# Rework of the output tail (normalisation split between VectorE, ScalarE and GpSimd, PSUM bank rotation, extent of the in-order schedule) and of the first blocks' weight-chunk sizes

A Trainium2 kernel in Tile, reviewed for correctness before it was run.

## The reference

~~~python
import math
import jax, jax.numpy as jnp
from jax import lax
import numpy as np
D_MODEL = 4096
BATCH = 1
SEQ = 256
DEPTH = 1
MIX_WIDTH = 2 * D_MODEL
D_SSM = MIX_WIDTH // 2
SSM_HEADDIM = 64
SSM_HEADS = D_SSM // SSM_HEADDIM
SSM_GROUPS = 8
SSM_HEADS_PER_GROUP = SSM_HEADS // SSM_GROUPS
SSM_STATE = 128
SSM_CHUNK = 128
D_XBC = D_SSM + 2 * SSM_GROUPS * SSM_STATE
D_LRU = MIX_WIDTH - D_SSM
LRU_BLOCK = 256
LRU_HEADS = D_LRU // LRU_BLOCK
LRU_C = 8.0
CONV_WIDTH = 4
NORM_EPS = 1e-5
DEEPNORM_ALPHA = (2.0 * DEPTH) ** 0.25
DEEPNORM_BETA = (8.0 * DEPTH) ** -0.25
SPLIT_SIZES = (D_SSM, D_XBC, SSM_HEADS, D_LRU, D_LRU)
SPLIT_POINTS = tuple(int(v) for v in np.cumsum(SPLIT_SIZES)[:-1])
D_IN_PROJ = sum(SPLIT_SIZES)
kernel_name = "hymba_style_ssd_rglru_deepnorm"
def _causal_depthwise_conv(u, w, b):
    ch = u.shape[-1]
    y = lax.conv_general_dilated(
        u, w[:, None, :].astype(u.dtype), window_strides=(1,),
        padding=[(w.shape[0] - 1, 0)],
        dimension_numbers=("NWC", "WIO", "NWC"), feature_group_count=ch)
    return y + b.astype(u.dtype)
def _segsum(a):
    t = a.shape[-1]
    a_rep = jnp.broadcast_to(a[..., None], a.shape + (t,))
    strict = jnp.tril(jnp.ones((t, t), dtype=bool), -1)
    seg = jnp.cumsum(jnp.where(strict, a_rep, 0.0), axis=-2)
    lower = jnp.tril(jnp.ones((t, t), dtype=bool))
    return jnp.where(lower, seg, -jnp.inf)
def _ssd_chunked(xh, dt, a, bm, cm):
    bsz, s = xh.shape[0], xh.shape[1]
    nc = s // SSM_CHUNK
    g, r, p, n = SSM_GROUPS, SSM_HEADS_PER_GROUP, SSM_HEADDIM, SSM_STATE
    x = (xh * dt[..., None]).reshape(bsz, nc, SSM_CHUNK, g, r, p)
    a_dt = (dt * a).reshape(bsz, nc, SSM_CHUNK, g, r).transpose(0, 3, 4, 1, 2)
    bm = bm.reshape(bsz, nc, SSM_CHUNK, g, n)
    cm = cm.reshape(bsz, nc, SSM_CHUNK, g, n)
    a_cs = jnp.cumsum(a_dt, axis=-1)
    lmat = jnp.exp(_segsum(a_dt))
    cb = jnp.einsum("bclgn,bcsgn->bgcls", cm, bm)
    y_diag = jnp.einsum("bgcls,bgrcls,bcsgrp->bclgrp", cb, lmat, x)
    decay_states = jnp.exp(a_cs[..., -1:] - a_cs)
    states = jnp.einsum("bclgn,bgrcl,bclgrp->bcgrpn", bm, decay_states, x)
    chunk_tot = jnp.pad(a_cs[..., -1], [(0, 0), (0, 0), (0, 0), (1, 0)])
    decay_chunk = jnp.exp(_segsum(chunk_tot))
    states = jnp.concatenate([jnp.zeros_like(states[:, :1]), states], axis=1)
    prev_states = jnp.einsum("bgrzc,bcgrpn->bzgrpn", decay_chunk, states)[:, :-1]
    y_off = jnp.einsum("bclgn,bcgrpn,bgrcl->bclgrp", cm, prev_states, jnp.exp(a_cs))
    return (y_diag + y_off).reshape(bsz, s, g, r, p)
def _lin_combine(c1, c2):
    a1, b1 = c1
    a2, b2 = c2
    return (a1 * a2, a2 * b1 + b2)
def _hybrid_layer(x, w_in, ssd_conv_w, ssd_conv_b, ssd_dt_bias, ssd_a_log, ssd_d,
                  ssd_norm_w, lru_conv_w, lru_conv_b, lru_wa, lru_ba, lru_wx, lru_bx,
                  lru_lambda, w_out, ln_g, ln_b):
    dtype = x.dtype
    bsz, s, _ = x.shape
    f32 = jnp.float32
    proj = x @ w_in.astype(dtype)
    z, xbc, dt_raw, lx, lg = jnp.split(proj, SPLIT_POINTS, axis=-1)
    xbc = jax.nn.silu(_causal_depthwise_conv(xbc, ssd_conv_w, ssd_conv_b))
    xs, bm, cm = jnp.split(xbc, (D_SSM, D_SSM + SSM_GROUPS * SSM_STATE), axis=-1)
    g, r = SSM_GROUPS, SSM_HEADS_PER_GROUP
    xs_h = xs.astype(f32).reshape(bsz, s, g, r, SSM_HEADDIM)
    bm = bm.astype(f32).reshape(bsz, s, g, SSM_STATE)
    cm = cm.astype(f32).reshape(bsz, s, g, SSM_STATE)
    dt = jax.nn.softplus(dt_raw.astype(f32) + ssd_dt_bias.astype(f32)).reshape(bsz, s, g, r)
    a = -jnp.exp(ssd_a_log.astype(f32)).reshape(g, r)
    y = _ssd_chunked(xs_h, dt, a, bm, cm) + ssd_d.astype(f32).reshape(g, r)[..., None] * xs_h
    y = y.reshape(bsz, s, D_SSM) * jax.nn.silu(z.astype(f32))
    yg = y.reshape(bsz, s, SSM_GROUPS, D_SSM // SSM_GROUPS)
    yg = yg * lax.rsqrt(jnp.mean(yg * yg, axis=-1, keepdims=True) + NORM_EPS)
    ssd_out = (yg.reshape(bsz, s, D_SSM) * ssd_norm_w.astype(f32)).astype(dtype)
    u = _causal_depthwise_conv(lx, lru_conv_w, lru_conv_b)
    ub = u.reshape(bsz, s, LRU_HEADS, LRU_BLOCK)
    gate_r = jax.nn.sigmoid(jnp.einsum("bshi,hij->bshj", ub, lru_wa.astype(dtype)) + lru_ba.astype(dtype))
    gate_i = jax.nn.sigmoid(jnp.einsum("bshi,hij->bshj", ub, lru_wx.astype(dtype)) + lru_bx.astype(dtype))
    gate_r = gate_r.reshape(bsz, s, D_LRU).astype(f32)
    gate_i = gate_i.reshape(bsz, s, D_LRU).astype(f32)
    log_a = -LRU_C * jax.nn.softplus(-lru_lambda.astype(f32)) * gate_r
    a_t = jnp.exp(log_a)
    b_t = jnp.sqrt(-jnp.expm1(2.0 * log_a)) * (gate_i * u.astype(f32))
    _, h = lax.associative_scan(_lin_combine, (a_t, b_t), axis=1)
    lru_out = (h * jax.nn.silu(lg.astype(f32))).astype(dtype)
    mix = jnp.concatenate([ssd_out, lru_out], axis=-1)
    res = (DEEPNORM_ALPHA * x + mix @ w_out.astype(dtype)).astype(f32)
    mu = jnp.mean(res, axis=-1, keepdims=True)
    var = jnp.mean(jnp.square(res - mu), axis=-1, keepdims=True)
    out = (res - mu) * lax.rsqrt(var + NORM_EPS) * ln_g.astype(f32) + ln_b.astype(f32)
    return out.astype(dtype)
def setup_inputs(seed: int = 0) -> dict:
    key = jax.random.key(seed)
    ks = jax.random.split(key, 20)
    f32 = jnp.float32
    L = DEPTH
    x = jax.random.normal(ks[0], (BATCH, SEQ, D_MODEL), f32)
    w_in = jax.random.normal(ks[1], (L, D_MODEL, D_IN_PROJ), f32) * D_MODEL ** -0.5
    ssd_conv_w = jax.random.normal(ks[2], (L, CONV_WIDTH, D_XBC), f32) * CONV_WIDTH ** -0.5
    ssd_conv_b = jax.random.normal(ks[3], (L, D_XBC), f32) * 0.01
    dt0 = jnp.exp(jax.random.uniform(ks[4], (L, SSM_HEADS), f32)
                  * (math.log(0.1) - math.log(0.001)) + math.log(0.001))
    ssd_dt_bias = dt0 + jnp.log(-jnp.expm1(-dt0))
    ssd_a_log = jnp.log(jax.random.uniform(ks[5], (L, SSM_HEADS), f32, 1.0, 16.0))
    ssd_d = 1.0 + 0.01 * jax.random.normal(ks[6], (L, SSM_HEADS), f32)
    ssd_norm_w = 1.0 + 0.01 * jax.random.normal(ks[7], (L, D_SSM), f32)
    lru_conv_w = jax.random.normal(ks[8], (L, CONV_WIDTH, D_LRU), f32) * CONV_WIDTH ** -0.5
    lru_conv_b = jax.random.normal(ks[9], (L, D_LRU), f32) * 0.01
    lru_wa = jax.random.normal(ks[10], (L, LRU_HEADS, LRU_BLOCK, LRU_BLOCK), f32) * LRU_BLOCK ** -0.5
    lru_ba = jax.random.normal(ks[11], (L, LRU_HEADS, LRU_BLOCK), f32) * 0.01
    lru_wx = jax.random.normal(ks[12], (L, LRU_HEADS, LRU_BLOCK, LRU_BLOCK), f32) * LRU_BLOCK ** -0.5
    lru_bx = jax.random.normal(ks[13], (L, LRU_HEADS, LRU_BLOCK), f32) * 0.01
    a_c = jax.random.uniform(ks[14], (L, D_LRU), f32, 0.9, 0.999)
    a_base = a_c ** (1.0 / LRU_C)
    lru_lambda = jnp.log(a_base) - jnp.log1p(-a_base)
    w_out = jax.random.normal(ks[15], (L, MIX_WIDTH, D_MODEL), f32) * (MIX_WIDTH ** -0.5) * DEEPNORM_BETA
    ln_g = 1.0 + 0.01 * jax.random.normal(ks[16], (L, D_MODEL), f32)
    ln_b = 0.01 * jax.random.normal(ks[17], (L, D_MODEL), f32)
    return {"x": x, "w_in": w_in, "ssd_conv_w": ssd_conv_w, "ssd_conv_b": ssd_conv_b,
            "ssd_dt_bias": ssd_dt_bias, "ssd_a_log": ssd_a_log, "ssd_d": ssd_d,
            "ssd_norm_w": ssd_norm_w, "lru_conv_w": lru_conv_w, "lru_conv_b": lru_conv_b,
            "lru_wa": lru_wa, "lru_ba": lru_ba, "lru_wx": lru_wx, "lru_bx": lru_bx,
            "lru_lambda": lru_lambda, "w_out": w_out, "ln_g": ln_g, "ln_b": ln_b}
def reference(x, w_in, ssd_conv_w, ssd_conv_b, ssd_dt_bias, ssd_a_log, ssd_d, ssd_norm_w,
              lru_conv_w, lru_conv_b, lru_wa, lru_ba, lru_wx, lru_bx, lru_lambda,
              w_out, ln_g, ln_b):
    h = x
    for layer in range(DEPTH):
        h = _hybrid_layer(h, w_in[layer], ssd_conv_w[layer], ssd_conv_b[layer],
                          ssd_dt_bias[layer], ssd_a_log[layer], ssd_d[layer],
                          ssd_norm_w[layer], lru_conv_w[layer], lru_conv_b[layer],
                          lru_wa[layer], lru_ba[layer], lru_wx[layer], lru_bx[layer],
                          lru_lambda[layer], w_out[layer], ln_g[layer], ln_b[layer])
    return h
_first_inputs = setup_inputs
def setup_inputs(seed=0):
    import zlib
    import numpy as np
    out = dict(_first_inputs(seed))
    spreads = {}
    factors = {'ssd_conv_b': 8.0,
     'ssd_d': 200.0,
     'ssd_norm_w': 200.0,
     'lru_conv_b': 165.912,
     'lru_ba': 200.0,
     'lru_bx': 200.0,
     'ln_g': 189.288,
     'ln_b': 188.553,
     'lru_wa': 49.992,
     'lru_wx': 28.64,
     'lru_lambda': 40.864,
     'ssd_dt_bias': 6.036,
     'ssd_a_log': 6.057,
     'lru_conv_w': 8.0}
    for name, (base, spread) in spreads.items():
        noise = np.random.default_rng([zlib.crc32(name.encode()), seed]).standard_normal(out[name].shape)
        drawn = base * np.exp(spread * noise) if base else spread * noise
        out[name] = __import__('jax').numpy.asarray(drawn.astype(out[name].dtype))
    for name, factor in factors.items():
        out[name] = (out[name] * factor).astype(out[name].dtype)
    return out
_narrow_inputs = setup_inputs
def setup_inputs(seed=0):
    out = dict(_narrow_inputs(seed))
    wider = {'ssd_dt_bias': 12.0,
     'ssd_a_log': 12.0,
     'ssd_d': 6.11,
     'ssd_norm_w': 6.41,
     'ln_g': 6.46,
     'ln_b': 6.46}
    for name, times in wider.items():
        mean = out[name].mean()
        out[name] = (mean + times * (out[name] - mean)).astype(out[name].dtype)
    return out
_drawn_inputs = setup_inputs
def setup_inputs(seed=0):
    import zlib
    import numpy as np
    out = dict(_drawn_inputs(seed))
    spreads = {}
    factors = {}
    for name, (base, spread) in spreads.items():
        noise = np.random.default_rng([zlib.crc32(name.encode()), seed]).standard_normal(out[name].shape)
        drawn = base * np.exp(spread * noise) if base else spread * noise
        out[name] = __import__('jax').numpy.asarray(drawn.astype(out[name].dtype))
    for name, factor in factors.items():
        out[name] = (out[name] * factor).astype(out[name].dtype)
    return out
~~~

## The kernel before

This version passed the check below.

Parts that the change does not touch are left out, as marked.

~~~python
import contextlib
import math
import concourse.bass as bass
import concourse.tile as tile
from concourse import mybir
F32 = mybir.dt.float32
F32R = mybir.dt.float32r
I32 = mybir.dt.int32
AF = mybir.ActivationFunctionType
ALU = mybir.AluOpType
P = 128
D = 4096
S = 256
KT = D // P
NP = KT // 2
SP = (2, 4, 6, 8, 10, 12)
EPS = 1e-5
ALPHA = 2.0 ** 0.25
LAG = 3
ON_ACT = ((2, 4, 6), (3, 6))
Z0, X0, B0, C0, DT0, LX0, LG0 = 0, 4096, 8192, 9216, 10240, 10304, 14400
LCW, LCB, LBA, LBX, LLAM, SCW, SCB, SNW, MSK, NPK = 0, 128, 160, 192, 224, 256, 448, 496, 528, 534
def body(tc, xT, x, wl, ws, wz, wd, wc, wq, wg, pk, hv, ln_g, ln_b, out):
    nc = tc.nc
    act, dve, pe, pool, dma = nc.scalar, nc.vector, nc.tensor, nc.gpsimd, nc.sync.dma_start
    stack = contextlib.ExitStack()
    with stack:
        ent = stack.enter_context
        con = ent(tc.tile_pool(name="con", bufs=1))
        ap = ent(tc.tile_pool(name="ap", bufs=1))
        wp = ent(tc.tile_pool(name="wp", bufs=1))
        wk_cm = tc.tile_pool(name="wk", bufs=1)
        wk = wk_cm.__enter__()
        ps = ent(tc.tile_pool(name="ps", bufs=1, space=bass.MemoryType.PSUM))
        dram = ent(tc.tile_pool(name="dram", bufs=1, space=bass.MemoryType.DRAM))
        def bank(i, shape=(P, 512), name="acc"):
            return ps.tile(list(shape), F32, name=name, tag=f"b{i}", bufs=1)
        class Small:
            banks, n = (4, 5, 6, 7), 0
            def tile(self, shape, dtype=F32, name="mp"):
                self.n += 1
                return bank(self.banks[self.n % len(self.banks)], shape, name)
        mp = Small()
        pkt = con.tile([P, NPK], F32, name="pkt")
        hvt = con.tile([P, 3, 64], F32, name="hvt")
        ident = con.tile([P, P], F32, name="ident")
        mler = con.tile([P, P], F32R, name="mler")
        mgtr = con.tile([P, P], F32R, name="mgtr")
        mle = mler.bitcast(F32)
        mhalf = con.tile([P, 2], F32, name="mhalf")
        c8 = con.tile([P, 32], F32, name="c8")
        nc8 = con.tile([P, 32], F32, name="nc8")
        dt = con.tile([P, 2, 64], F32, name="dt")
        adh = con.tile([P, 2, 64], F32R, name="adh")
        adl = con.tile([P, 2, 64], F32R, name="adl")
        dec = con.tile([P, 64], F32, name="dec")
        ea = con.tile([P, 64], F32, name="ea")
        na = con.tile([P, 64], F32, name="na")
        def load_consts():
# ... lines 60 to 62 left out
        def make_masks():
            pool.memset(ident, 0.0)
            mle0, mgt = t2k("mle0", [P, P]), t2k("mgt0", [P, P])
            pool.memset(mle0, 1.0)
            pool.memset(mgt, 1.0)
            pool.memset(mhalf, -0.5)
            pool.affine_select(out=ident, in_=ident, compare_op=ALU.not_equal, fill=1.0, base=0,
                               pattern=[[-1, P]], channel_multiplier=1)
            pool.affine_select(out=mle0, in_=mle0, compare_op=ALU.is_ge, fill=0.0, base=0,
                               pattern=[[1, P]], channel_multiplier=-1)
            pool.affine_select(out=mgt, in_=mgt, compare_op=ALU.is_gt, fill=0.0, base=0,
                               pattern=[[-1, P]], channel_multiplier=1)
            act.copy(mler, mle0)
            act.copy(mgtr, mgt)
        def exp_small(dst, src, n):
            xc, k, r = t2k("ex", [P, n]), t2k("ek", [P, n]), t2k("er", [P, n])
# ... lines 79 to 83 left out
            dve.scalar_tensor_tensor(out=r, in0=k, scalar=2.12194440054690583e-4, in1=r, op0=ALU.mult, op1=ALU.add)
            act.activation(r, r, AF.Exp, scale=0.25)
            yield
            dve.tensor_tensor(out=r, in0=r, in1=r, op=ALU.mult)
# ... lines 88 to 92 left out
            yield
        def softplus(dst, src, n, scale):
            def t(nm):
                return t2k(nm, [P, n])
# ... lines 97 to 108 left out
            dve.tensor_tensor(out=q, in0=q, in1=z, op=ALU.mult)
            dve.tensor_scalar(ax, src, scale, 0.0, op0=ALU.mult, op1=ALU.max)
            dve.tensor_tensor(out=dst, in0=ax, in1=q, op=ALU.add)
            yield
        pend = []
        def tick():
            for g in list(pend):
                if g not in pend:
                    continue
                try:
                    next(g)
                except StopIteration:
                    pend.remove(g)
# ... lines 122 to 129 left out
        def rawtile(shape=(P, 4, 512), name="raw"):
            return wp.tile(list(shape), F32, name=name, tag="raw", bufs=3)
        def hitile(shape=(P, 4, 512)):
            return wp.tile(list(shape), F32R, name="hi", tag="hi", bufs=3)
        def lotile(shape=(P, 4, 512)):
            return wp.tile(list(shape), F32R, name="lo", tag="lo", bufs=3)
        def rest(lo, raw, hi):
            dve.tensor_tensor(out=lo, in0=raw, in1=hi.bitcast(F32), op=ALU.subtract)
        def split(raw):
            hi, lo = hitile(raw.shape), lotile(raw.shape)
            act.copy(hi, raw)
            rest(lo, raw, hi)
            return hi, lo
        A = [None] * NP
        def newpair(p):
            A[p] = ap.tile([P, 8 if p in SP else 4, 2, P], F32R, name="A", tag=f"A{p}", bufs=1)
        def split_a(p, s0, raw):
            n = raw.shape[1]
            act.copy(A[p][:, s0:s0 + n, 0, :], raw)
            dve.tensor_tensor(out=A[p][:, s0:s0 + n, 1, :], in0=raw, in1=A[p][:, s0:s0 + n, 0, :].bitcast(F32),
                              op=ALU.subtract)
        def mtile(shape, dtype=F32, name="ma"):
            return wk.tile(shape, dtype, name=name, tag=tags[1], bufs=tags[2])
        def load_pair(src):
            xr = mtile([P, 4, P])
            pool.dma_start(out=xr.rearrange("p a s -> p (a s)"), in_=src)
            return xr
        def build(p, xr):
# ... lines 158 to 166 left out
        def three(a, p, slot, hi, lo, start, stop):
            sh, sl = A[p][:, slot, 0, :], A[p][:, slot, 1, :]
            pe.matmul(a, lhsT=sh, rhs=hi, start=start, stop=False)
            pe.matmul(a, lhsT=sh, rhs=lo, start=False, stop=False)
            pe.matmul(a, lhsT=sl, rhs=hi, start=False, stop=stop)
        tags = [10, "ma", 3]
        held = []
# ... lines 174 to 177 left out
        def drain():
            while held:
                ops, mm, after = held.pop()
                mm(ops)
                if after is not None:
                    after()
                tick()
        def cblock(chunks, banks, after, hook=None, sizes=(4,) * 8, only=None):
            accs = []
            jobs = []
            k0 = 0
            for n in sizes:
                def prep(k0=k0, n=n):
                    raw = rawtile([P, n, 512]) if n > 1 else t2k("w0", [P, 1, 512])
                    dma(raw, chunks[k0 // 4][:, k0 % 4:k0 % 4 + n, :])
                    if only is not None:
                        only(k0, n)
                    return split(raw)
                def mm(ops, k0=k0, n=n):
                    hi, lo = ops
                    if not accs:
                        accs.extend(bank(i) for i in banks)
                    for k in range(n):
                        kt = k0 + k
# ... lines 202 to 204 left out
                        if kt % 2:
                            if hook is not None:
                                hook(kt // 2)
                            if k < n - 1:
# ... lines 209 to 215 left out
        def sblock(quads, begin, after, hook=None):
            b = {}
            final = [False]
            def get(i):
                if i not in b:
# ... lines 221 to 223 left out
            for p in range(NP):
# ... lines 225 to 238 left out
                def mm(ops, p=p):
# ... lines 240 to 249 left out
                    else:
                        hd, ld, ht, lt = ops
                        for nb, slot, h, l, i in ((1, 0, hd, ld, 0), (3, 7, hd, ld, 1), (2, 2, hd, ld, 2),
# ... lines 253 to 256 left out
                            if nb == 2:
                                tick()
                    if hook is not None:
                        hook(p)
                    if p == SP[-1]:
                        start(begin(b, final))
                def done():
                    final[0] = True
                    if after is not None:
                        after()
                unit(prep, mm, done if p == NP - 1 else None)
        def t2k(nm, shape=None, dtype=F32):
            return wk.tile(shape or [P, 2, S], dtype, name=nm, tag="t", bufs=tags[0])
        def stage(a):
            us = [t2k("us", [P, 512]) for _ in range(2)]
            for sb in range(2):
                act.copy(us[sb], a[sb])
            return us
        def turn(us, c0):
            p = mp.tile([P, 2, S], F32, name="mp")
            for c in range(2):
                for sb in range(2):
                    pe.transpose(out=p[:, c, sb * P:(sb + 1) * P], in_=us[sb][:, c0 + c * P:c0 + (c + 1) * P],
                                 identity=ident)
            return p
        def conv(u, wbase, bbase, stride, chans):
            y = t2k("cv")
            for c in range(2):
                ct = chans[c]
                w = lambda j: pkt[:, wbase + j * stride + ct:wbase + j * stride + ct + 1]
                act.activation(y[:, c, :], u[:, c, :], AF.Identity, bias=pkt[:, bbase + ct:bbase + ct + 1],
                               scale=w(3))
            yield
            for c in range(2):
# ... lines 291 to 298 left out
        def gen_l(h, a):
# ... lines 300 to 310 left out
            uh, ul = t2k("uh", None, F32R), t2k("ul", None, F32R)
            act.copy(uh, u)
            dve.tensor_tensor(out=ul, in0=u, in1=uh.bitcast(F32), op=ALU.subtract)
            yield
            gh = wk.tile([P, 2, 2, 256], F32R, name="gh", tag="y", bufs=1)
            for g in range(2):
                act.copy(gh[:, g], graw[g])
            gl = []
            for g in range(2):
                q = wk.tile([P, 2, 256], F32R, name="gl", tag="bc", bufs=2)
# ... lines 321 to 324 left out
            for g in range(2):
                p = mp.tile([P, 2, 256], F32, name="mp")
                for j in range(2):
                    sl = slice(j * P, (j + 1) * P)
                    for i in range(2):
                        pe.matmul(p[:, j, :], lhsT=gh[:, g, i, sl], rhs=uh[:, i, :], start=(i == 0), stop=False)
                        pe.matmul(p[:, j, :], lhsT=gh[:, g, i, sl], rhs=ul[:, i, :], start=False, stop=False)
                        pe.matmul(p[:, j, :], lhsT=gl[g][:, i, sl], rhs=uh[:, i, :], start=False, stop=(i == 1))
                ps.append(p)
                yield
# ... lines 335 to 346 left out
            if h == 0:
                while not ready:
                    next(pre)
            at, th = t2k("at"), t2k("th")
            for j in range(2):
                o = 2 * h + j
                act.activation(at[:, j, :], r[:, j, :], AF.Exp, scale=nc8[:, o:o + 1])
                act.activation(th[:, j, :], r[:, j, :], AF.Tanh, scale=c8[:, o:o + 1])
            yield
            dve.tensor_tensor(out=r, in0=at, in1=at, op=ALU.mult)
            yield
            dve.scalar_tensor_tensor(out=th, in0=r, scalar=1.0, in1=th, op0=ALU.add, op1=ALU.mult)
            act.activation(th, th, AF.Sqrt, scale=2.0 ** 40)
            yield
            dve.scalar_tensor_tensor(out=gi, in0=th, scalar=2.0 ** -20, in1=gi, op0=ALU.mult, op1=ALU.mult)
# ... lines 362 to 366 left out
            yield
            pool.dma_start(out=mixd[1, h], in_=hh)
            yield
        ready = []
        mixd = dram.tile([2, NP, P, 2, S], F32, name="mixd")
        def gen_pre():
# ... lines 373 to 377 left out
            dve.tensor_scalar(c8, c8, 8.0, None, op0=ALU.mult)
            ready.append(True)
            yield
            yield from exp_small(na, hvt[:, 1, :], 64)
# ... lines 382 to 396 left out
        def gen_dt(a):
            t = t2k("dtc", [P, S])
            av = a.rearrange("p (b h s) -> p b h s", b=2, h=2)
            tv = t.rearrange("p (b s) -> p b s", b=2)
            act.copy(tv, av[:, :, 1, :])
            dve.tensor_tensor(out=tv, in0=av[:, :, 0, :], in1=tv, op=ALU.add)
            yield
            yield
            p = mp.tile([P, 2, P], F32, name="mp")
            for c in range(2):
                pe.transpose(out=p[:, c, :], in_=t[:, c * P:(c + 1) * P], identity=ident)
            raw = t2k("dtr", [P, 2, 64])
            rl = t2k("dtl", [P, 2, 64])
            act.copy(rl, p[:, :, 64:128])
            dve.tensor_tensor(out=raw, in0=p[:, :, 0:64], in1=rl, op=ALU.add)
            dve.tensor_tensor(out=raw, in0=raw, in1=hvt[:, 0, :].unsqueeze(1).broadcast_to([P, 2, 64]), op=ALU.add)
# ... lines 413 to 415 left out
            dve.scalar_tensor_tensor(out=raw, in0=dt, scalar=-1.0, in1=na.unsqueeze(1).broadcast_to([P, 2, 64]),
                                     op0=ALU.mult, op1=ALU.mult)
            dve.tensor_scalar(raw, raw, -1e36, None, op0=ALU.max)
            act.copy(adh, raw)
            dve.tensor_tensor(out=adl, in0=raw, in1=adh.bitcast(F32), op=ALU.subtract)
            for _ in range(3):
                yield
            p = mp.tile([P, 2, 64], F32, name="mp")
            for i, (m, c) in enumerate(((mgtr, 0), (mler, 1))):
                pe.matmul(p[:, i, :], lhsT=m, rhs=adh[:, c, :], start=True, stop=False)
                pe.matmul(p[:, i, :], lhsT=m, rhs=adl[:, c, :], start=False, stop=True)
            act.activation(dec, p[:, 0, :], AF.Exp)
            act.activation(ea, p[:, 1, :], AF.Exp)
            yield
        def dt_part(k0, st):
            if k0 == 0:
                mp.banks = (4, 5, 6)
                st["a"] = bank(7, name="mp")
            if k0 % 8 == 0:
                st["raw"] = mtile([P, 8, 64], name="dtw")
                dma(st["raw"], wd[k0 // 8])
            if k0 % 4 == 0:
                st["w"] = w = wk.tile([P, 4, 2, 64], F32R, name="dts", tag="dts", bufs=1)
                r = st["raw"][:, k0 % 8:k0 % 8 + 4, :]
                act.copy(w[:, :, 0, :], r)
                dve.tensor_tensor(out=w[:, :, 1, :], in0=r, in1=w[:, :, 0, :].bitcast(F32), op=ALU.subtract)
            for kt in (k0, k0 + 1):
                pe.matmul(st["a"], lhsT=st["w"][:, kt % 4, :, :].rearrange("p a b -> p (a b)"),
                          rhs=A[kt // 2][:, kt % 2 * 2:kt % 2 * 2 + 2, :, :].rearrange("p a b s -> p (a b s)"),
                          start=(kt == 0), stop=(kt == KT - 1))
        dts = {}
        def begin_dt():
            if "g" not in dts:
                dts["g"] = start(gen_dt(dts["a"]))
                mp.banks = (4, 5, 6, 7)
        def begin_l15(a):
            begin_l(15)(a)
            begin_dt()
        pre = gen_pre()
        first = (1,) * 6 + (2,) * 5 + (4,) * 4
        j0 = cblock(wl[0], (0, 1), begin_l(0), sizes=first, only=load_x)
        j1 = cblock(wl[1], (2, 3), begin_l(1), sizes=first)
        run(j for q in zip(j0, j1) for j in q)
        for h in range(2, 16):
            run(cblock(wl[h], (h % 2 * 2, h % 2 * 2 + 1), begin_l(h) if h < 15 else begin_l15,
                       hook=(lambda p: dt_part(2 * p, dts)) if h == 15 else None))
        bcs = {}
        def gen_bc(g, us, c0):
            for _ in range(8 if c0 else 1):
                yield
            u = turn(us, c0)
            yield
            y = yield from conv(u, SCW, SCB, 48, (32 + g, 40 + g))
            bc = wk.tile([P, 2, S], F32, name="bc", tag="bc", bufs=2)
            act.activation(bc, y, AF.Silu)
            yield
            p = mp.tile([P, 3, P], F32, name="mp")
            pe.transpose(out=p[:, 2, :], in_=bc[:, 0, 0:P], identity=ident)
            for c in range(2):
                sl = slice(c * P, (c + 1) * P)
                pe.matmul(p[:, c, :], lhsT=bc[:, 0, sl], rhs=bc[:, 1, sl], start=True, stop=True)
            btm = wk.tile([P, P], F32, name="btm", tag="btm", bufs=2)
            act.copy(btm, p[:, 2, :])
            cbm = wk.tile([P, 2, P], F32, name="cbm", tag="cbm", bufs=2)
            dve.tensor_tensor(out=cbm, in0=p[:, 0:2, :], in1=mle.unsqueeze(1).broadcast_to([P, 2, P]), op=ALU.mult)
            bcs[g] = (bc, btm, cbm)
            yield
        def gen_x(g, xb, us, c0, y):
            h0 = 8 * g + 4 * xb
            for _ in range(8 if c0 else 1):
                yield
            u = turn(us, c0)
            yield
            ct = 4 * g + 2 * xb
            xc = yield from conv(u, SCW, SCB, 48, (ct, ct + 1))
            act.activation(xc, xc, AF.Silu)
            yield
            xtp = mp.tile([P, 2, 2, P], F32, name="mp")
            for c in range(2):
                for i in range(2):
                    pe.transpose(out=xtp[:, c, i, :], in_=xc[:, i, c * P:(c + 1) * P], identity=ident)
            yield
            flush(dts["g"])
            while g not in bcs:
                yield
            bc, btm, cbm = bcs[g]
# ... lines 502 to 516 left out
            for c in range(2):
# ... lines 518 to 524 left out
                sp = mp.tile([P, 4, P], F32, name="mp")
                fl = lambda t: t.rearrange("p a b -> p (a b)")
                pe.matmul(fl(sp), lhsT=mgtr, rhs=fl(rh), start=True, stop=False)
                pe.matmul(fl(sp), lhsT=mgtr, rhs=fl(rl), start=False, stop=True)
                L = t2k("L", [P, 4, P])
                act.activation(L, sp, AF.Exp)
# ... lines 531 to 534 left out
            yp = mp.tile([P, 2, 4, 64], F32, name="mp")
            sp = mp.tile([P, 2, 256], F32, name="mp")
            for c in range(2):
                for i in range(4):
                    pe.matmul(yp[:, c, i, :], lhsT=ml[c][:, i, :], rhs=xdt[:, c, i, :], start=True, stop=True)
            pe.matmul(sp[:, 0, :], lhsT=btm, rhs=xd.rearrange("p h d -> p (h d)"), start=True, stop=True)
            st = t2k("st", [P, 256])
            act.copy(st, sp[:, 0, :])
            yield
            pe.matmul(sp[:, 1, :], lhsT=bc[:, 1, P:2 * P], rhs=st, start=True, stop=True)
            dve.tensor_tensor(out=ys, in0=yp, in1=ys, op=ALU.add)
            yo = t2k("yo", [P, 4, 64])
# ... lines 547 to 550 left out
        def gen_z(g, a, y):
# ... lines 552 to 557 left out
            ss = wk.tile([P, 2], F32, name="ss", tag="ss", bufs=2)
            rs = wk.tile([P, 2], F32, name="rs", tag="rs", bufs=2)
# ... lines 560 to 563 left out
            dve.tensor_scalar(ss, ss, 1.0 / 512, EPS, op0=ALU.mult, op1=ALU.add)
            pool.tensor_tensor(out=rs, in0=ss, in1=mhalf, op=ALU.pow)
            yield
            for sb in range(2):
                yf = y[:, sb].rearrange("p a b -> p (a b)")
                dve.tensor_scalar(yf, yf, rs[:, sb:sb + 1], None, op0=ALU.mult)
            yield
            yield
            for sb in range(2):
                yf = y[:, sb].rearrange("p a b -> p (a b)")
                p = mp.tile([P, 4, P], F32, name="mp")
                for i in range(4):
                    pe.transpose(out=p[:, i, :], in_=yf[:, i * P:(i + 1) * P], identity=ident)
                raw = t2k("mr", [P, 4, P])
                dve.tensor_tensor(out=raw, in0=p,
                                  in1=pkt[:, SNW + 4 * g:SNW + 4 * g + 4].unsqueeze(2).broadcast_to([P, 4, P]),
                                  op=ALU.mult)
                for q in range(2):
                    pool.dma_start(out=mixd[0, 2 * g + q][:, :, sb * P:(sb + 1) * P], in_=raw[:, 2 * q:2 * q + 2, :])
                yield
        xg, ys, zg = {g: [] for g in range(8)}, {}, [None]
        def ytile(g):
            if g not in ys:
                ys[g] = wk.tile([P, 2, 2, 256], F32, name="y", tag="y", bufs=1)
# ... lines 588 to 618 left out
        spill = dram.tile([8, 2, P, 512], F32, name="spill")
        def gen_combos(half):
            def load(i):
                return load_pair(mixd[half, SP[i]].rearrange("p k s -> p (k s)"))
            nx = load(0)
            for _ in range(4):
# ... lines 625 to 632 left out
        def gen_reload():
            for r in range(8):
# ... lines 635 to 637 left out
                yield
        def xloads(rs):
            xa = []
            for sb, r in rs:
                xa.append(t2k("xa", [P, 512]))
                pool.dma_start(out=xa[-1], in_=x[r, sb])
            return xa
        def gen_o1(r, a):
            xa = xloads(((0, r), (1, r)))
            yield
            for sb in range(2):
                dve.scalar_tensor_tensor(out=xa[sb], in0=xa[sb], scalar=ALPHA, in1=a[sb],
                                         op0=ALU.mult, op1=ALU.add)
                pool.dma_start(out=spill[r, sb], in_=xa[sb])
                yield
        def add(out, i0, i1):
            dve.tensor_tensor(out=out, in0=i0, in1=i1, op=ALU.add)
        def sums(b, dst, scale, tile):
            def onto(d, v):
                if scale is None:
                    add(d, d, v)
                else:
                    dve.scalar_tensor_tensor(out=d, in0=d, scalar=scale, in1=v, op0=ALU.mult, op1=ALU.add)
            u, v = tile("u"), tile("v")
            act.copy(v, b[1])
            onto(dst[0], v)
            add(u, v, b[6])
# ... lines 665 to 674 left out
        def gen_s1(j, b, final):
            xa = xloads(((0, 2 * j), (0, 2 * j + 1), (1, 2 * j), (1, 2 * j + 1)))
            yield
            yield from sums(b, xa, ALPHA, lambda nm: t2k(nm, [P, 512]))
            while not final[0]:
                yield
            for i, nb in ((0, 2), (2, 4), (1, 3), (3, 8)):
                add(xa[i], xa[i], b[nb])
                pool.dma_start(out=spill[2 * j + i % 2, i // 2], in_=xa[i])
            yield
        run(cblock(wc[0], (0, 1), lambda a: start(gen_o1(0, a)),
                   hook=lambda p: start(gen_combos(1)) if p == 0 else None))
        in_order = tc.manual_schedule(engines={mybir.EngineType.DVE, mybir.EngineType.Activation})
        in_order.__enter__()
        mp.banks = (6, 7)
        run(cblock(wc[1], (4, 5), lambda a: start(gen_o1(1, a))))
        def to_ssd(p):
# ... lines 692 to 695 left out
            build(p, ma.pop(p))
        fin = rg = R = Q = st = at = None
        def end_lru():
            nonlocal wk, fin, rg, st
            for q in list(pend):
                flush(q)
            wk_cm.__exit__(None, None, None)
            fin = wk = ent(tc.tile_pool(name="fin", bufs=1))
            tags[:] = 4, "t", 4
            rg = fin.tile([P, 2, D], F32, name="rg")
            st = fin.tile([P, 2, 8, 6], F32, name="bst", tag="bst", bufs=1)
# ... lines 707 to 709 left out
        def gen_rows():
# ... lines 711 to 713 left out
            at0 = t2k("at0", [P, 4, 32])
            pool.memset(at0, 0.0)
            pool.memset(at0[:, :, 3:5], 1.0)
            for t in at:
                act.copy(t, at0)
            for q in range(2):
                G = t2k("G", [P, 512])
                pool.memset(G, 0.0)
                for j in range(4):
                    sl = slice(j * 1024 + q * 512, j * 1024 + q * 512 + 512)
                    dma(G[32 * j:32 * j + 3, :], ln_g[sl].partition_broadcast(3))
                    dma(G[32 * j + 3:32 * j + 6, :], ln_b[sl].partition_broadcast(3))
                yield
                yield
                gh, gl = t2k("Gh", [P, 512], F32R), t2k("Gl", [P, 512])
                act.copy(gh, G)
                dve.tensor_tensor(out=gl, in0=G, in1=gh.bitcast(F32), op=ALU.subtract)
                dve.tensor_scalar(gl, gl, pkt[:, MSK + 1:MSK + 2], None, op0=ALU.mult)
# ... lines 732 to 734 left out
        def part(sb, r):
            return rg[:, sb, r * 512:(r + 1) * 512]
        def reload(r, sb):
            pool.dma_start(out=part(sb, r), in_=spill[r, sb])
        def gcol(r):
            gc = t2k("gc", [P, 512])
            pool.dma_start(out=gc, in_=ln_g[r * 512:(r + 1) * 512].partition_broadcast(P))
            return gc
        def evac2(r, sb, a, gc):
# ... lines 744 to 747 left out
            yield
            dve.tensor_tensor(out=d, in0=d, in1=gc, op=ALU.mult)
            yield
        def gen_o2(r, a):
            gc = gcol(r)
            for sb in range(2):
                yield from evac2(r, sb, a[sb], gc)
        def gen_s2(j, b, final):
            rs = [(sb, r) for sb in range(2) for r in (2 * j, 2 * j + 1)]
            dst = [part(sb, r) for sb, r in rs]
            yield from sums(b, dst, None, lambda nm: t2k(nm, [P, 512]))
            gc = [gcol(2 * j), gcol(2 * j + 1)]
            while not final[0]:
                yield
            for i, nb in ((0, 2), (2, 4), (1, 3), (3, 8)):
                add(dst[i], dst[i], b[nb])
            yield
            for i, (sb, r) in enumerate(rs):
                dve.bn_stats(out=st[:, sb, r, :], in_=dst[i])
                dve.tensor_tensor(out=dst[i], in0=dst[i], in1=gc[i % 2], op=ALU.mult)
                yield
        def finish(sb, a, gc):
            def col(nm, n=1, dtype=F32):
                return fin.tile([P, n], dtype, name=nm, tag=nm, bufs=2)
            ev = evac2(7, sb, a, gc)
            next(ev)
            next(ev)
            ag, rs, m = col("ag", 2), col("lrs"), col("lm")
            dve.bn_aggr(out=ag, in_=st[:, sb].rearrange("p a b -> p (a b)"))
            dve.tensor_scalar(rs, ag[:, 1:2], EPS, None, op0=ALU.add)
            pool.tensor_tensor(out=rs, in0=rs, in1=mhalf[:, 0:1], op=ALU.pow)
            next(ev)
            t = at[sb]
            dve.scalar_tensor_tensor(out=t[:, :, 0:2], in0=ag[:, 0:1].unsqueeze(2).broadcast_to([P, 4, 2]),
                                     scalar=-1.0, in1=rs.unsqueeze(2).broadcast_to([P, 4, 2]),
                                     op0=ALU.mult, op1=ALU.mult)
            dve.scalar_tensor_tensor(out=m, in0=ag[:, 0:1], scalar=-1.0, in1=rs, op0=ALU.mult, op1=ALU.mult)
            dve.tensor_tensor(out=t[:, :, 2], in0=m.broadcast_to([P, 4]), in1=t[:, :, 0].bitcast(F32),
                              op=ALU.subtract)
            dg = t2k("dg", [P, P])
            dve.tensor_scalar(dg, ident, rs, None, op0=ALU.mult)
            yield
            p = mp.tile([P, P], F32, name="mp")
            pe.transpose(out=p, in_=at[sb].rearrange("p a b -> p (a b)").bitcast(F32), identity=ident)
            A6 = []
            for j in range(4):
                A6.append(Q[:, (4 * sb + j) * P:(4 * sb + j + 1) * P])
                if j == 0:
                    dve.tensor_scalar(A6[j], p, pkt[:, MSK + 2 + j:MSK + 3 + j], None, op0=ALU.mult)
                else:
                    act.activation(A6[j], p, AF.Copy, scale=pkt[:, MSK + 2 + j:MSK + 3 + j])
            yield
            for q in range(8):
                sl = slice(q * 512, (q + 1) * 512)
                p = mp.tile([P, 512], F32, name="mp")
                on_act = q in ON_ACT[sb]
                pe.matmul(p, lhsT=A6[q // 2], rhs=R[:, (q % 2) * 512:(q % 2) * 512 + 512], start=True,
                          stop=not on_act)
                if on_act:
                    pe.matmul(p, lhsT=dg, rhs=rg[:, sb, sl], start=False, stop=True)
                    act.copy(rg[:, sb, sl], p)
                else:
                    dve.scalar_tensor_tensor(out=rg[:, sb, sl], in0=rg[:, sb, sl], scalar=rs, in1=p,
                                             op0=ALU.mult, op1=ALU.add)
                dma(out[sb * P:(sb + 1) * P, sl], rg[:, sb, sl])
                if q % 2:
                    yield
        def first2(p):
            if p == 0:
                start(gen_combos(0))
                start(gen_reload())
        run(cblock(wc[2], (4, 5), lambda a: start(gen_o2(0, a)), hook=first2))
        run(cblock(wc[3], (0, 6), lambda a: start(gen_o2(1, a))))
        for j in (1, 2):
            sblock(wq[2 + j], lambda b, f, j=j: gen_s2(j, b, f), None)
        run(cblock(wc[4], (4, 5), lambda a: start(gen_o2(6, a)), hook=lambda p: start(gen_rows()) if p == 4 else None))
        in_order.__exit__(None, None, None)
        kept, tail = {}, {}
        def half(sb, ch):
            hi, lo = kept[ch]
            for k in range(4):
                kt = ch * 4 + k
                three(tail[sb], kt // 2, kt % 2 * 2 + sb, hi[:, k, :], lo[:, k, :], kt == 0, kt == KT - 1)
        def tail_job(ch):
            def prep():
                raw = rawtile()
                dma(raw, wc[5][ch])
                kept[ch] = split(raw)
            def mm(ops):
                if ch == 0:
                    mp.banks = (1, 2, 3, 7)
                    tail[0], tail[1] = bank(0), bank(6)
                half(0, ch)
                if 0 < ch <= 8 - LAG:
                    tick()
                    half(1, ch - 1)
            return prep, mm
        run(tail_job(ch) for ch in range(8))
        gc7 = gcol(7)
        drain()
        for q in list(pend):
            flush(q)
        f0 = finish(0, tail[0], gc7)
        next(f0)
        for ch in range(8 - LAG, 8):
            half(1, ch)
            if ch > 8 - LAG:
                next(f0, None)
        f1 = finish(1, tail[1], gc7)
        next(f1)
        for _ in f0:
            pass
        for _ in f1:
            pass
def kernel(x, w_in, ssd_conv_w, ssd_conv_b, ssd_dt_bias, ssd_a_log, ssd_d, ssd_norm_w, lru_conv_w, lru_conv_b,
           lru_wa, lru_ba, lru_wx, lru_bx, lru_lambda, w_out, ln_g, ln_b):
    import numpy as np
    import concourse.bacc as bacc
    from concourse.bass_utils import run_bass_kernel_spmd
    def selectors():
        row = np.arange(P) % 32
        sel = [np.isin(row, (0, 2, 3)), np.isin(row, (1, 4))] + [np.arange(P) // 32 == j for j in range(4)]
        return np.stack(sel, axis=1).astype(np.float32)
    def cols(v):
        return np.asarray(v).reshape(-1, P).T
    def chunks(w, n):
        return np.ascontiguousarray(w.reshape(-1, n, P, w.shape[1]).transpose(0, 2, 1, 3))
    x2 = np.asarray(x)[0]
    wi, wt = np.asarray(w_in)[0], np.asarray(w_out)[0]
    def quads(w):
        q = w.reshape(NP, 2, P, 2, 512)
        return np.stack([q[:, k, :, h] for k, h in ((0, 1), (0, 0), (1, 1), (1, 0))], axis=2)
    wl = [chunks(np.concatenate([wi[:, c + 256 * h:c + 256 * (h + 1)] for c in (LG0, LX0)], axis=1), 4)
          for h in range(16)]
    ws = []
    for g in range(0, 8, 2):
        bc = [np.concatenate([wi[:, c + P * q:c + P * (q + 1)] for c in (B0, C0)], axis=1) for q in (g, g + 1)]
        xs = [wi[:, X0 + 256 * q:X0 + 256 * (q + 1)] for q in range(2 * g, 2 * g + 4)]
        ws += [chunks(np.concatenate(q, axis=1), 4) for q in ((bc[0], xs[0]), (xs[1], bc[1]), (xs[2], xs[3]))]
    pk = np.concatenate(
        [cols(np.asarray(lru_conv_w)[0]), cols(lru_conv_b), cols(lru_ba), cols(lru_bx), cols(lru_lambda),
         cols(np.asarray(ssd_conv_w)[0]), cols(ssd_conv_b), cols(ssd_norm_w),
         selectors()], axis=1)
    ins = {
        "xT": chunks(x2.T, 4),
        "x": x2.reshape(2, P, 8, 512).transpose(2, 0, 1, 3),
        "wl": np.stack(wl),
        "ws": np.stack(ws),
        "wz": np.stack([chunks(wi[:, Z0 + 512 * g:Z0 + 512 * (g + 1)], 4) for g in range(8)]),
        "wd": chunks(wi[:, DT0:DT0 + 64], 8),
        "wc": np.stack([chunks(wt[D * k:D * (k + 1), 512 * r:512 * (r + 1)], 4)
                        for k, r in ((1, 0), (1, 1), (0, 0), (0, 1), (0, 6), (0, 7))]),
        "wq": np.stack([quads(wt[D * k:D * (k + 1), 1024 * j:1024 * (j + 1)])
                        for k, j in ((1, 1), (1, 2), (1, 3), (0, 1), (0, 2))]),
# ... lines 902 to 907 left out
    }
    nc = bacc.Bacc("TRN2", target_bir_lowering=False, num_devices=1)
    arrays, args = {}, []
    for name, a in ins.items():
        a = np.ascontiguousarray(a)
        arrays[f"in_{name}"] = a
        args.append(nc.dram_tensor(f"in_{name}", a.shape, mybir.dt.from_np(a.dtype), kind="ExternalInput").ap())
    args.append(nc.dram_tensor("out_0", (S, D), F32, kind="ExternalOutput").ap())
# ... lines 916 to 920 left out
~~~

## The change

The last normalisation step stops using a diagonal matmul for the columns handled off VectorE. ScalarE scales the residual slice and copies the PSUM row term to SBUF, and GpSimd adds the two. The in-order schedule of VectorE and ScalarE now covers the whole tail, six PSUM banks rotate there instead of four, and the last matmuls of the second row half are interleaved more finely with the first half's finish. The first two projection blocks read their weights in pairs after the six single tiles, so that matmuls start sooner.

~~~diff
--- before.py
+++ after.py
@@ -16,9 +16,9 @@
 SP = (2, 4, 6, 8, 10, 12)
 EPS = 1e-5
 ALPHA = 2.0 ** 0.25
 LAG = 3
-ON_ACT = ((2, 4, 6), (3, 6))
+ON_POOL = ((2, 4, 6), (1, 3, 5))
 Z0, X0, B0, C0, DT0, LX0, LG0 = 0, 4096, 8192, 9216, 10240, 10304, 14400
 LCW, LCB, LBA, LBX, LLAM, SCW, SCB, SNW, MSK, NPK = 0, 128, 160, 192, 224, 256, 448, 496, 528, 534
 def body(tc, xT, x, wl, ws, wz, wd, wc, wq, wg, pk, hv, ln_g, ln_b, out):
     nc = tc.nc
@@ -451,9 +451,9 @@
         def begin_l15(a):
             begin_l(15)(a)
             begin_dt()
         pre = gen_pre()
-        first = (1,) * 6 + (2,) * 5 + (4,) * 4
+        first = (1,) * 6 + (2,) * 13
         j0 = cblock(wl[0], (0, 1), begin_l(0), sizes=first, only=load_x)
         j1 = cblock(wl[1], (2, 3), begin_l(1), sizes=first)
         run(j for q in zip(j0, j1) for j in q)
         for h in range(2, 16):
@@ -783,10 +783,8 @@
                                      op0=ALU.mult, op1=ALU.mult)
             dve.scalar_tensor_tensor(out=m, in0=ag[:, 0:1], scalar=-1.0, in1=rs, op0=ALU.mult, op1=ALU.mult)
             dve.tensor_tensor(out=t[:, :, 2], in0=m.broadcast_to([P, 4]), in1=t[:, :, 0].bitcast(F32),
                               op=ALU.subtract)
-            dg = t2k("dg", [P, P])
-            dve.tensor_scalar(dg, ident, rs, None, op0=ALU.mult)
             yield
             p = mp.tile([P, P], F32, name="mp")
             pe.transpose(out=p, in_=at[sb].rearrange("p a b -> p (a b)").bitcast(F32), identity=ident)
             A6 = []
@@ -799,14 +797,14 @@
             yield
             for q in range(8):
                 sl = slice(q * 512, (q + 1) * 512)
                 p = mp.tile([P, 512], F32, name="mp")
-                on_act = q in ON_ACT[sb]
-                pe.matmul(p, lhsT=A6[q // 2], rhs=R[:, (q % 2) * 512:(q % 2) * 512 + 512], start=True,
-                          stop=not on_act)
-                if on_act:
-                    pe.matmul(p, lhsT=dg, rhs=rg[:, sb, sl], start=False, stop=True)
-                    act.copy(rg[:, sb, sl], p)
+                pe.matmul(p, lhsT=A6[q // 2], rhs=R[:, (q % 2) * 512:(q % 2) * 512 + 512], start=True, stop=True)
+                if q in ON_POOL[sb]:
+                    t = t2k("pc", [P, 512])
+                    act.activation(rg[:, sb, sl], rg[:, sb, sl], AF.Copy, scale=rs)
+                    act.copy(t, p)
+                    pool.tensor_tensor(out=rg[:, sb, sl], in0=rg[:, sb, sl], in1=t, op=ALU.add)
                 else:
                     dve.scalar_tensor_tensor(out=rg[:, sb, sl], in0=rg[:, sb, sl], scalar=rs, in1=p,
                                              op0=ALU.mult, op1=ALU.add)
                 dma(out[sb * P:(sb + 1) * P, sl], rg[:, sb, sl])
@@ -820,13 +818,12 @@
         run(cblock(wc[3], (0, 6), lambda a: start(gen_o2(1, a))))
         for j in (1, 2):
             sblock(wq[2 + j], lambda b, f, j=j: gen_s2(j, b, f), None)
         run(cblock(wc[4], (4, 5), lambda a: start(gen_o2(6, a)), hook=lambda p: start(gen_rows()) if p == 4 else None))
-        in_order.__exit__(None, None, None)
         kept, tail = {}, {}
-        def half(sb, ch):
+        def half(sb, ch, ks=range(4)):
             hi, lo = kept[ch]
-            for k in range(4):
+            for k in ks:
                 kt = ch * 4 + k
                 three(tail[sb], kt // 2, kt % 2 * 2 + sb, hi[:, k, :], lo[:, k, :], kt == 0, kt == KT - 1)
         def tail_job(ch):
             def prep():
@@ -834,9 +831,9 @@
                 dma(raw, wc[5][ch])
                 kept[ch] = split(raw)
             def mm(ops):
                 if ch == 0:
-                    mp.banks = (1, 2, 3, 7)
+                    mp.banks = (1, 2, 3, 4, 5, 7)
                     tail[0], tail[1] = bank(0), bank(6)
                 half(0, ch)
                 if 0 < ch <= 8 - LAG:
                     tick()
@@ -848,18 +845,23 @@
         for q in list(pend):
             flush(q)
         f0 = finish(0, tail[0], gc7)
         next(f0)
-        for ch in range(8 - LAG, 8):
-            half(1, ch)
-            if ch > 8 - LAG:
-                next(f0, None)
+        half(1, 5)
+        half(1, 6)
+        next(f0)
+        half(1, 7, range(2))
+        next(f0)
+        half(1, 7, range(2, 4))
         f1 = finish(1, tail[1], gc7)
+        next(f1)
+        next(f0)
         next(f1)
         for _ in f0:
             pass
         for _ in f1:
             pass
+        in_order.__exit__(None, None, None)
 def kernel(x, w_in, ssd_conv_w, ssd_conv_b, ssd_dt_bias, ssd_a_log, ssd_d, ssd_norm_w, lru_conv_w, lru_conv_b,
            lru_wa, lru_ba, lru_wx, lru_bx, lru_lambda, w_out, ln_g, ln_b):
     import numpy as np
     import concourse.bacc as bacc
~~~

## The check

The check is the build for the chip, then a run in the instruction-level simulator with its race detector on. The run must end, and the outputs must be finite and agree with the reference within bounds. The ways it can end:

A. it passes
B. a data race: two accesses to the same memory (SBUF, PSUM or DRAM) that nothing orders, a PSUM bank conflict among them
C. a semaphore race: a wait that different increments can meet, or an increment or clear that is not ordered with a wait and can change what the wait sees
D. deadlock or hang: instructions wait on each other for ever, whether the build finds the cycle, the simulator stops, or the run times out
E. NaN or inf turns up in an output or on the way
F. wrong values: finite, but they differ from the reference by more than the check allows
G. a read of memory that was never written or still holds another tile's data, or an access out of bounds
H. the build refuses the kernel: no space, an operand or instruction that the hardware rules do not allow, or a check of the builder such as low-precision accumulation
I. the chip stops the program with an error

## The review, before the run

**In-order region over the tail (most risk).** `in_order.__exit__` moves from before `kept, tail = {}, {}` to the end. DVE and ACT now keep program order there. The tags below are checked in turn.

- `hi`/`lo`, 3 slots. `kept[ch]` lives until `half(1, ch)`. Chunk `ch` needs the slot of `ch-3`, released by `half(1, ch-3)` inside `mm(ch-2)`. `unit` is not shown; with one unit held, that `mm` precedes `prep(ch)`. Chunk 7 needs chunk 4, finished in `mm(5)`. Chunks 5, 6 and 7 then fill the three slots and nothing follows them.
- With a longer hold, those matmuls would still need only earlier splits and free banks 0 and 6.
- Banks 0 and 6 were last used by the preceding blocks. Their readers are emitted by the ticks of `wc[4]`, before the tail's splits could depend on them, or by earlier ticks.
- Tag `t`, 4 slots. `gc7` is last read in the first stage of `f1`. The first `pc` tile comes after that, since `q = 0, 1` of `sb = 0` take the DVE branch. Six `pc` tiles follow. Each is released by a GpSimd add that needs only ACT work emitted before it.
- `ag`, `lrs`, `lm`: `bufs=2`, one tile each for `f0` and `f1`.

**PSUM banks.** `mp.banks = (1, 2, 3, 4, 5, 7)` excludes 0 and 6, which hold the `tail` accumulators. Banks 4 and 5 held the `wc[4]` results. Their readers, `gen_o2(6, a)`, are flushed before `finish` asks for its first `mp` tile.

The tile order is transpose 0, q0, q1, q2, q3, transpose 1, q4, and so on. The seventh tile reuses the first bank, whose readers (the `A6` copies) are already emitted. Every `mp` tile is read directly after it is written.

**Generator counts.** `finish` yields after the statistics, after `A6`, and after q = 1, 3, 5 and 7, six in all. The bare `next(f0)` is called four times and `next(f1)` twice, so no `StopIteration` escapes. The two loops exhaust both generators, so all 16 slices are stored.

**Accumulation.** `half(1, 5)`, `half(1, 6)`, `half(1, 7, range(2))` and `half(1, 7, range(2, 4))` cover kt 20 to 31 once. Earlier jobs gave kt 0 to 19. `start` fires at 0 and `stop` at 31, before `next(f1)` reads `tail[1]`.

**New GpSimd path.** `act.activation(rg..., AF.Copy, scale=rs)` gives `rg * rs`, `act.copy(t, p)` takes the row term out of PSUM, and GpSimd adds them. This is the same expression as the DVE branch. GpSimd touches only SBUF, as the Trainium skill's "PSUM — Partial Sum Buffer" requires.

A `Copy` with a per-partition scale already exists for `A6`. `rs` is a `[P, 1]` F32 tile already passed whole as a scalar to DVE. The in-place scaling, the add and the output DMA are ordered by Tile through `rg`.

Rebinding `t` is harmless: the transpose reads `at[sb]`, not `t`. The matmul now has `start=True, stop=True` with no second addend, so each group closes. Nothing refers to `dg` or `ON_ACT` any more.

**First blocks.** 6 + 2·13 = 32 tiles. All later `k0` are even, so `chunks[k0 // 4][:, k0 % 4:k0 % 4 + n, :]` never crosses a chunk. Both blocks use the same sizes, so `zip(j0, j1)` loses nothing. Two-tile units at both `k0 % 4 == 0` and `2` already ran in the old version at k0 6 to 14. The old `k0` values all still occur, so an equality test on `k0` in the unseen `load_x` still fires. A test on `n == 4` would not.

**Space and initialisation.** `pc` has the 2 KiB shape already in tag `t` and is fully written before use. All eight column slices of `rg` are filled before the final loop.

The least trusted place is the in-order tail's interplay with slot allocation, with the unseen `load_x` second.

A 0.89, B 0.01, C 0.01, D 0.04, E 0.01, F 0.01, G 0.01, H 0.02, I 0.00

Forecast: A

## The result

The version passed the check. It also gave the right result on a Trainium2 chip.

## Which parts matter

Each of these was run through the same check:

- the change without its part at lines 455 to 455 (from `first = (1,) * 6 + (2,) * 5 + (4,) * 4`) of the kernel before: passed the check

## Why

**In-order region over the tail.** `in_order.__exit__(None, None, None)` now comes last, so DVE and ACT follow code order through both `finish` generators. The stall to look for is an early instruction on those engines that waits, directly or through another engine, for a slot that only a later one frees. The new tail interleaves the two generators as follows.

1. `f0` statistics.
2. `half(1, 5)` and `half(1, 6)`.
3. `f0` transpose and `A6`.
4. Half of chunk 7.
5. `f0` q = 0, 1.
6. The rest of chunk 7.
7. `f1` statistics.
8. `f0` q = 2, 3.
9. `f1` transpose and `A6`.
10. The rest of `f0`, then the rest of `f1`.

**Statistics tiles.** `f1` writes its `lrs` tile in step 7, while `f0` still reads its own in steps 8 and 10. `tag=nm, bufs=2` gives each generator a slot. With one slot, the DVE write in step 7 would wait for `f0`'s readers, and some of those are later in the same DVE order. That is a deadlock (not run).

**PSUM banks.** `mp.banks = (1, 2, 3, 4, 5, 7)` leaves out 0 and 6, which hold `tail[0]` and `tail[1]`. Suppose bank 6 were in the rotation and `f0`'s transpose drew it. That transpose (step 3) would wait for the readers of `tail[1]` (step 7). `f0`'s `A6` copies on DVE and ACT need the transpose and come before step 7 in code order, so nothing could move (not run).

Counting `finish`'s own tiles, the order is transpose 0, q0, q1, q2, q3, transpose 1, q4. The seventh tile reuses the first one's bank, and the `A6` copies that read the first tile are already emitted.

**Accumulation into `tail[1]`.** `0 < ch <= 8 - LAG` with `LAG = 3` covers chunks 0 to 4, and the four literal calls cover 5 to 7, with chunk 7 in two parts. `stop` at kt 31 is emitted before the first `next(f1)`. The literals 5, 6 and 7 now tie the code to `LAG = 3`. With `LAG = 4`, chunk 4 would never reach `tail[1]`, so the last column slice of half the rows would be wrong, and with it the mean and variance that normalise those rows (not run).

**The GpSimd path.** ACT scales `rg` in place with `AF.Copy, scale=rs`. `act.copy(t, p)` brings the row term to SBUF, and GpSimd adds the two. Tile orders these and the output `dma` through the `rg` slice and `t`. Handing `p` straight to `pool.tensor_tensor` would break the rule of the Trainium skill's page "PSUM — Partial Sum Buffer" that GpSimd has no access to PSUM.

A `pc` tile is released by a GpSimd add whose operands come from ACT instructions emitted before it, so no `pc` tile waits for its slot on work emitted later. The row matmul is now alone in its group and has `stop=True`. Rebinding `t` is harmless because the transpose reads `at[sb]`.

**Generator count.** `finish` yields six times. `next(f0)` is called four times without a default and `next(f1)` twice, so neither is exhausted early, and the loops run the rest.

**First blocks.** 6 + 2·13 = 32, and every two-tile read starts at an even `k0`, so none crosses a chunk. The change without this part also passed, so the tail rework stands without it. The new sizes with the old tail were not run.

**Not settled.** `unit`, `load_x`, `get` in `sblock`, the start of `evac2` and parts of `gen_rows` are left out. The exact order of held units against splits, and which banks `sblock` draws, therefore rest on the passing runs rather than on lines that can be read here.

## On a chip

Two engines that meet in one PSUM bank and quadrant are, by the Trainium skill's page "PSUM — Partial Sum Buffer", reported by the hardware as an error and not arbitrated. The check counts such a conflict among its data races and found none. The version also gave the right result on a Trainium2 chip, which speaks for what was run there. Nothing shown speaks of other inputs or of how the speed changed.

## The review in hindsight

The forecast was right. The deciding steps were the slot and bank walk under the longer in-order region ("`ag`, `lrs`, `lm`: `bufs=2`, one tile each for `f0` and `f1`", and banks 0 and 6 kept out of the rotation) and the count of `next` calls against six yields.

Two steps were thin. "Their readers are emitted by the ticks of `wc[4]`, before the tail's splits could depend on them" is stated as fact about banks 0 and 6, but it depends on `unit` and on `sblock`'s bank choice, both left out. The line on `bufs=2` gave the count without saying why it matters: `f1` takes its `lrs` tile before `f0`'s last reads of its own, so one slot would have locked. The hard-coded chunk numbers were counted, but their tie to `LAG` was not mentioned.

## What to carry to other kernels

When an in-order schedule is stretched over interleaved generators, write out the emission order and check, for each tag and bank, that no write waits for a reader that stands later on an ordered engine. Count yields against bare `next` calls, and check that hand-unrolled chunk numbers still join up with the loop that covers the rest. When work moves to GpSimd, make sure its PSUM operand is first copied to SBUF by ScalarE or VectorE.
